# A change to a kernel

A Trainium2 kernel in Tile for eight cores. Each change is traced through the code before it is run; then its result is given, and at the end why.

## The inputs

From the reference program:

~~~python
D_MODEL = 1024
BATCH = 1
SEQ = 512
DEPTH = 1
MLA_HEADS = 8
MLA_NOPE_DIM = 64
MLA_ROPE_DIM = 32
MLA_V_DIM = 64
MLA_Q_RANK = 256
MLA_KV_RANK = 128
MOBA_HEADS = 8
MOBA_HEAD_DIM = 64
MOBA_BLOCK = 256
MOBA_TOPK = 3
MOBA_Q_CHUNK = 32
D_FF = 4 * D_MODEL
ROPE_THETA = 10000.0
NORM_EPS = 1e-6
Q_BLOCK = 128
NEG_INF = -1e30
MLA_WIDTH = MLA_HEADS * MLA_V_DIM
MOBA_WIDTH = MOBA_HEADS * MOBA_HEAD_DIM
MIX_WIDTH = MLA_WIDTH + MOBA_WIDTH
IN_COLS = MLA_Q_RANK + MLA_KV_RANK + MLA_ROPE_DIM + 3 * MOBA_WIDTH
kernel_name = 'hymba_mla_moba_sandwich_layer'
_drawn_inputs = setup_float32
def setup_float32(seed: int = 0) -> dict:
    key = jax.random.key(0)
    ks = jax.random.split(key, 14)
    def nrm(k, shape, scale):
        return jax.random.normal(k, shape, jnp.float32) * scale
    def gain(k, n):
        return 1.0 + 0.05 * jax.random.normal(k, (DEPTH, n), jnp.float32)
    return {
        'x': nrm(ks[0], (BATCH, SEQ, D_MODEL), 1.0),
        'attn_pre_g': gain(ks[1], D_MODEL),
        'w_in': nrm(ks[2], (DEPTH, D_MODEL, IN_COLS), D_MODEL ** -0.5),
        'mla_q_norm_g': gain(ks[3], MLA_Q_RANK),
        'w_mla_q_up': nrm(ks[4], (DEPTH, MLA_Q_RANK, MLA_HEADS * (MLA_NOPE_DIM + MLA_ROPE_DIM)), MLA_Q_RANK ** -0.5),
        'mla_kv_norm_g': gain(ks[5], MLA_KV_RANK),
        'w_mla_kv_up': nrm(ks[6], (DEPTH, MLA_KV_RANK, MLA_HEADS * (MLA_NOPE_DIM + MLA_V_DIM)), MLA_KV_RANK ** -0.5),
        'w_out': nrm(ks[7], (DEPTH, MIX_WIDTH, D_MODEL), MIX_WIDTH ** -0.5),
        'attn_post_g': gain(ks[8], D_MODEL),
        'mlp_pre_g': gain(ks[9], D_MODEL),
        'w_up': nrm(ks[10], (DEPTH, D_MODEL, D_FF), D_MODEL ** -0.5),
        'w_down': nrm(ks[11], (DEPTH, D_FF, D_MODEL), D_FF ** -0.5),
        'mlp_post_g': gain(ks[12], D_MODEL),
    }
def setup_float32(seed=0):
    import zlib
    import numpy as np
    out = dict(_drawn_inputs(seed))
    spreads = {}
    factors = {}
    for name, (base, spread) in spreads.items():
        noise = np.random.default_rng([zlib.crc32(name.encode()), seed]).standard_normal(out[name].shape)
        drawn = base * np.exp(spread * noise) if base else spread * noise
        out[name] = __import__('jax').numpy.asarray(drawn.astype(out[name].dtype))
    for name, factor in factors.items():
        out[name] = (out[name] * factor).astype(out[name].dtype)
    return out
def setup_inputs():
    return {k: jnp.asarray(v).astype(jnp.bfloat16) for k, v in setup_float32(0).items()}
~~~

## The kernel

This version passes the check below. Parts that the changes do not touch are left out, as marked.

~~~python
import math
import ml_dtypes
import numpy as np
import concourse.bass as bass
from concourse import mybir
BF = mybir.dt.bfloat16
F32 = mybir.dt.float32
ACT = mybir.ActivationFunctionType
ALU = mybir.AluOpType
AX = mybir.AxisListType
GROUPS = [list(range(8))]
EPS = 1e-6
S, D = 512, 1024
def input_shard_spec():
    eight = ("core_a", "core_b", "hbm")
    return {
        "x": (None, eight, None),
        "w_mla_q_up": (None, None, eight),
        "w_mla_kv_up": (None, None, eight),
        "w_up": (None, None, eight),
        "w_down": (None, eight, None),
    }
def _tables():
    bf = ml_dtypes.bfloat16
    pos = np.arange(S, dtype=np.float32)
    def angles(half):
        inv = (1.0 / (np.float32(10000.0) ** (np.arange(half, dtype=np.float32) / np.float32(half)))).astype(np.float32)
        return pos[:, None] * inv[None, :]
    a64 = angles(32)
    a32 = angles(16)
    cs = np.concatenate([np.cos(a64).T, np.sin(a64).T], axis=1)
    tabm = np.concatenate([np.cos(a32)[:, np.arange(32) % 16].T, np.sin(a32)[:, np.arange(32) % 16].T], axis=0).astype(bf)
    sel = np.zeros((128, 64), np.float32)
    for k in range(128):
        for e in range(2):
            sel[k, 32 * e + 16 * e + k % 16] = 1.0
    pa = np.arange(128)
    pair = ((pa[:, None] % 32 == pa[None, :] % 32) / 1024.0).astype(np.float32)
    hsel = np.zeros((4, 128), np.float32)
    hsel[pa // 32, pa] = 1.0
    hrows = np.zeros((128, 128), np.float32)
    hrows[0:4] = hsel
    tabs = np.concatenate([sel, hrows, pair], axis=1).astype(bf)
    kr = np.zeros((8, 64, 64), np.float32)
    for r in range(8):
        for t in range(64):
            tok = 64 * r + t
            c, s = np.cos(a32[tok]), np.sin(a32[tok])
            kr[r, t] = np.concatenate([c, c, -s, s])
    return cs.astype(bf), tabs, tabm, kr
def kernel(tc, ins, outs):
    nc = tc.nc
    PE, DVE, SC, GP, SP = nc.tensor, nc.vector, nc.scalar, nc.gpsimd, nc.sync
    ET = mybir.EngineType
# ... lines 55 to 59 left out
    def low():
        return nc.allow_low_precision(reason="sums of 256 squares, accumulated in fp32, rounded once as matmul operands")
    def after(inst, earlier):
        tc.add_manual_dep(
            inst.ins,
            earlier.ins.name,
            mybir.DependencyInfo(mybir.DependencyClass.Sync, mybir.DependencyReason.DATA),
            reason="keep the DMA engines free for the exchange",
        )
    with tc.sbuf_pool(name="sb", bufs=1) as sb, tc.psum_pool(name="ps", bufs=7) as ps, tc.psum_pool(
        name="pw", bufs=1
    ) as pw:
        def T(name, shape, dt=BF):
            return sb.tile(shape, dt, name=name)
        def bank(dt=F32):
            return ps.tile([128, 1024 if dt == BF else 512], dt, name="bank", tag="bank")
        uTo = T("uTo", [128, 8, 64])
        uTg = [T(f"uTg{i}", [128, 4, 512]) for i in range(2)]
        cTo = T("cTo", [128, 4, 64])
        cTg = [T("cTg0", [128, 8, 2, 64]), T("cTg1", [128, 512])]
        kT = [T(f"kT{h}", [128, 512]) for h in range(2)]
        mixT = T("mixT", [128, 8, 64])
        mixR = T("mixR", [128, 8, 64])
        u2To = T("u2To", [128, 2, 2, 4, 32])
        u2Tg = [T(f"u2Tg{i}", [128, 8, (2, 2, 4, 4, 4)[i], 32]) for i in range(5)]
        yP = [T(f"yP{i}", [128, 1024]) for i in range(4)]
        yR = [T(f"yR{i}", [128, 1024]) for i in range(4)]
        oB = [T(f"oB{i}", [128, 256]) for i in range(3)]
        oG = [T(f"oG{i}", [(32, 16, 16)[i], 8, 1024]) for i in range(3)]
        shared = [uTg[0], uTg[1], *cTg, kT[0], mixR, *u2Tg, *yR, *oG]
        wt = T("wt", [128, 512])
        wps = pw.tile([128, 512], F32, name="wps")
        def warm(n, cols=512):
            for _ in range(n):
                PE.matmul(wps[:, 0:cols], wt[:, 0:128], wt[:, 0:cols], start=True, stop=True)
        with (
            tc.collective(replica_groups=GROUPS, shared_outs=[t[:] for t in shared], sems=30) as cc,
            tc.manual_schedule(engines={ET.PE, ET.SP, ET.Pool}),
        ):
            sems = iter(cc.sems)
            def exchange(dst, src, **pattern):
                sem = next(sems)
                inc = cc.remote_dma_broadcast_einops(dst, src, remote_sem=sem, **pattern)
                trigger = cc.last_trigger
                cc.wait_inc(sem, inc, acquire=[dst])
                return trigger
# ... lines 106 to 111 left out
            g8 = T("g8", [8, 128])
            SP.dma_start(out=g8[:], in_=ins["attn_pre_g"][0].rearrange("(k p) -> k p", p=128))
            SP.dma_start(out=wlat[:, 4:8], in_=w_in[:, 4:8, 0:416])
            SC.preload_act_table_set("natural_log_exp_and_others")
            ones = T("ones", [128, 128])
            DVE.memset(ones[:], 1.0)
            zeros = T("zeros", [128, 128])
            DVE.memset(zeros[:], 0.0)
            def select(dst, src, pattern, base, step, op, fill):
                GP.affine_select(
                    out=dst, in_=src, pattern=pattern, compare_op=op, fill=fill, base=base, channel_multiplier=step
                )
            ident_t = T("ident", [128, 128])
            ident = ident_t[:]
            select(ident, ones[:], [[-1, 128]], 0, 1, ALU.is_equal, 0.0)
            pid_gp = GP.partition_id()
            krt = T("krt", [64, 64], F32)
            GP.dma_start(out=krt[:], in_=kr_d[bass.ds(pid_gp, 1), :, :])
            rot_t = T("rot", [128, 128])
            rotm = rot_t[:]
            rot4 = rotm.rearrange("p (b h i) -> p b h i", b=2, h=2)
            zero4 = zeros[:].rearrange("p (b h i) -> p b h i", b=2, h=2)
            select(rot4[:, :, 0], zero4[:, :, 0], [[-64, 2], [-1, 32]], -32, 1, ALU.not_equal, -1.0)
            select(rot4[:, :, 1], zero4[:, :, 1], [[-64, 2], [-1, 32]], 0, 1, ALU.not_equal, 1.0)
            pid = SP.partition_id()
            gl = T("gl", [4, 128])
            DVE.memset(gl[:], 1.0)
# ... lines 139 to 160 left out
            def rsq(name, ms, lo=0, hi=128, power=-0.5, bias=None):
                ln = sb.tile([128, 1], F32, name=f"ln_{name}")
                SC.activation(ln[lo:hi], ms, ACT.Ln, bias=epst[lo:hi] if bias is None else bias)
                r = sb.tile([128, 1], F32, name=f"r_{name}")
                SC.activation(r[lo:hi], ln[lo:hi], ACT.Exp, scale=power)
                return r
# ... lines 167 to 180 left out
            for i in range(2):
# ... lines 182 to 186 left out
                sent_u = DVE.tensor_tensor(
                    uTo[:, 4 * i : 4 * i + 4],
                    tp[:, 0:256].rearrange("p (k t) -> p k t", k=4),
                    gT0[:, 4 * i : 4 * i + 4].unsqueeze(2).broadcast_to([128, 4, 64]),
                    ALU.mult,
                )
                exchange(
                    uTg[i][:].rearrange("p k (r t) -> p k r t", r=8), uTo[:, 4 * i : 4 * i + 4], repeat="R p k t -> S p k R t"
                )
            mask_n_t = T("mask_n", [128, 128])
            mask_n = mask_n_t[:]
            select(mask_n, zeros[:], [[-1, 128]], 0, 1, ALU.is_ge, -1e30)
            GP.memset(kT[1][64:65, :], 0.0)
            GP.memset(qT[1][64:65, :], 0.0)
            for h in range(2):
                GP.memset(va[h][:, :, 64:65], 1.0)
            wqu = T("wqu", [128, 2, 128])
            first = SP.dma_start(out=wqu[:, :, 0:96], in_=ins["w_mla_q_up"][0].rearrange("(k p) c -> p k c", p=128))
            after(first, sent_u)
            wkvu = T("wkvu", [128, 128])
            SP.dma_start(out=wkvu[:], in_=ins["w_mla_kv_up"][0])
            tabs = T("tabs", [128, 320])
            SP.dma_start(out=wv[:, 0:3], in_=w_in[:, 0:3, bass.ds(pid * 64 + 1440, 64)])
            sel = [tabs[:, 0:32], tabs[:, 32:64]]
            hsel, pair = tabs[0:4, 64:192], tabs[:, 192:320]
            gpost = T("gpost", [4, 768])
            SP.dma_start(out=gpost[:, 0:256], in_=ins["attn_post_g"][0].rearrange("(c f) -> c f", c=4))
            SP.dma_start(out=gpost[:, 256:512], in_=ins["mlp_pre_g"][0].rearrange("(c f) -> c f", c=4))
            SP.dma_start(out=gpost[:, 512:768], in_=ins["mlp_post_g"][0].rearrange("(c f) -> c f", c=4))
            lps, lps2 = bank(), bank()
            for i in range(2):
                for k in range(4 * i, 4 * i + 4):
# ... lines 219 to 251 left out
            qps = bank()
            def project_qk(lo, hi):
                for k in range(lo, hi):
                    PE.matmul(qps[:], wqk[:, k, :], uTg[k // 4][:, k % 4, :], start=k == 0, stop=k == 7)
# ... lines 256 to 277 left out
            t2 = T("t2", [128, 512])
            tabm = T("tabm", [128, 512])
            after(SP.dma_start(out=tabm[64:128, :], in_=tabm_d[:, :]), sent_c)
            SP.dma_start(out=wv[:, 3:8], in_=w_in[:, 3:8, bass.ds(pid * 64 + 1440, 64)])
            SP.dma_start(out=tabs[:], in_=tabs_d[:, :])
            wo = T("wo", [128, 8, 1024])
            wo_d = ins["w_out"][0].rearrange("(t r p) d -> t p r d", t=2, p=64)
            for i in range(2):
                for t in range(2):
                    SP.dma_start(out=wo[64 * t : 64 * t + 64, 4 * i : 4 * i + 4], in_=wo_d[t, :, 4 * i : 4 * i + 4])
                if i == 0:
                    xo = T("xo", [128, 2, 256])
                    for c in range(4):
                        SP.dma_start(
                            out=xo[32 * c : 32 * c + 32], in_=ins["x"][0].rearrange("(e t) (c f) -> c t e f", e=2, c=4)[c]
                        )
            wup = T("wup", [128, 8, 512])
            wdn = T("wdn", [128, 4, 1024])
            wup_d = ins["w_up"][0].rearrange("(k p) c -> p k c", p=128)
            wdn_d = ins["w_down"][0].rearrange("(k p) c -> p k c", p=128)
            SP.dma_start(out=wup[:, 0:4], in_=wup_d[:, 0:4])
            after(GP.tensor_scalar(wqu[:, :, 96:112], wqu[:, :, 80:96], -1.0, None, ALU.mult), sent_c)
            after(GP.tensor_copy(wqu[:, :, 112:128], wqu[:, :, 64:80]), sent_c)
            class Head:
                def __init__(self, h):
                    self.h = h
                    self.rows = (128, 65)[h]
                    self.nm = T(f"nm{h}", [128, 4], F32)
                    self.rec = T(f"rec{h}", [128, 4], F32)
                    self.dm = T(f"dm{h}", [128, 4, 128])
                    self.pT = {}
                    self.o, self.p, self.where, self.whereT = {}, {}, {}, {}
                def scores(self, tiles):
                    h, n_, b, off = self.h, self.rows, bank(), 0
                    for i in tiles:
                        n = 128 * (i + 1)
                        s_ = self.where[i] = b[:, off : off + n]
                        PE.matmul(s_, qT[h][0:n_, n - 128 : n], kT[h][0:n_, 0:n], start=True, stop=False)
                        PE.matmul(s_[:, n - 128 : n], ident, mask_n, start=False, stop=True)
                        off += n
                def scoresT(self, tiles):
                    h, n_, b, off = self.h, self.rows, bank(), 0
                    for i in tiles:
                        q = slice(128 * i, 128 * i + 128)
                        s_ = self.whereT[i] = b[:, off : off + 128 * (i + 1)].rearrange("p (j q) -> p j q", q=128)
                        for j in range(i + 1):
                            PE.matmul(
                                s_[:, j], kT[h][0:n_, 128 * j : 128 * j + 128], qT[h][0:n_, q], start=off == j == 0, stop=False
                            )
                        PE.matmul(s_[:, i], mask_n, ident, start=False, stop=False)
                        off += 128 * (i + 1)
                def maximum(self, i):
                    DVE.tensor_reduce(self.nm[:, i : i + 1], self.where[i], AX.X, ALU.max, negate=True)
                def diagonal(self, i):
                    DVE.tensor_scalar(self.dm[:, i], ident, self.nm[:, i : i + 1], None, ALU.mult)
                def probsT(self, i):
                    rhs = self.dm[:, i].unsqueeze(1).broadcast_to([128, i + 1, 128])
                    PE.matmul(self.whereT[i], ones[:], rhs, start=False, stop=True)
                    self.pT[i] = T(f"pT{i}", [128, i + 1, 128])
                    SC.activation(self.pT[i][:], self.whereT[i], ACT.Exp)
                def probs(self, i):
                    p = self.p[i] = T(f"p{self.h}{i}", [128, i + 1, 128])
                    SC.activation(
                        p[:], self.where[i].rearrange("p (j k) -> p j k", k=128), ACT.Exp, bias=self.nm[:, i : i + 1]
                    )
                def transpose(self, lo, hi):
                    b, off = bank(BF), 0
                    for i in range(lo, hi):
                        for j in range(i + 1):
                            PE.transpose(b[:, off : off + 128], self.p[i][:, j], ident)
                            off += 128
                    t, off = T(f"pTt{lo}", [128, off]), 0
                    for i in range(lo, hi):
                        self.pT[i] = t[:, off : off + 128 * (i + 1)].rearrange("p (j q) -> p j q", q=128)
                        off += 128 * (i + 1)
                    return t[:], b[:, 0:off]
                def values(self, lo, hi):
                    b = bank()
                    for i in range(lo, hi):
                        for j in range(i + 1):
                            PE.matmul(
                                b[:, 65 * (i - lo) : 65 * (i - lo) + 65], self.pT[i][:, j], va[self.h][:, j, :], start=j == 0, stop=j == i
                            )
                    self.o[lo] = b[:, 0 : 65 * (hi - lo)].rearrange("p (i d) -> p i d", d=65)
                def normalise(self, lo, hi):
                    h = self.h
                    DVE.reciprocal(self.rec[:, lo:hi].unsqueeze(2), self.o[lo][:, :, 64:65])
                    DVE.tensor_tensor(
                        on[:, lo:hi, 64 * h : 64 * h + 64],
                        self.o[lo][:, :, 0:64],
                        self.rec[:, lo:hi].unsqueeze(2).broadcast_to([128, hi - lo, 64]),
                        ALU.mult,
                    )
            on = T("on", [128, 4, 128])
            def mix(lo, hi):
                b = bank(BF)
                for i in range(lo, hi):
                    PE.transpose(b[:, 128 * (i - lo) : 128 * (i - lo) + 128], on[:, i, :], ident)
                return mixT[:, 2 * lo : 2 * hi, :], b[:, 0 : 128 * (hi - lo)].rearrange("p (s t) -> p s t", t=64)
            def evac(pair):
                return SC.activation(*pair, ACT.Copy)
            moba, mla = Head(1), Head(0)
            def project_v(ks):
                for k in ks:
                    for r in range(4):
                        PE.matmul(
                            vps[:, 64 * r : 64 * r + 64],
                            uTg[k // 4][:, k % 4, 128 * r : 128 * r + 128],
                            wv[:, k, :],
                            start=k == r == 0,
                            stop=k == 7 and r == 3,
                        )
            with tc.manual_schedule(engines={ET.DVE, ET.Activation}):
                SC.activation(qraw[:], qps[:], ACT.Copy)
                DVE.tensor_tensor(t1[:], qraw[:], cosq[:], ALU.mult)
                GP.tensor_tensor(t2[:, 256:512], qraw[:, 256:512], sinq[:, 256:512], ALU.mult)
                DVE.tensor_tensor(t2[:, 0:256], qraw[:, 0:256], sinq[:, 0:256], ALU.mult)
                mq, mk, mv, rps, vps = bank(), bank(), bank(), bank(), bank()
                for k in range(2):
                    PE.matmul(mq[:], wqu[:, k, :], cTg[0][:, :, k, :], start=k == 0, stop=k == 1)
                PE.matmul(mk[0:64, :], wkvu[:, 0:64], cTg[1][:], start=True, stop=True)
                SC.activation(qT[0][:], mq[:], ACT.Copy, scale=scale[0])
                SC.activation(kT[0][0:64, :], mk[0:64, :], ACT.Copy)
                DVE.tensor_tensor(qT[0][64:128, :], qT[0][64:128, :], tabm[64:128, :], ALU.mult)
                for r in range(4):
                    PE.matmul(
                        mv[:, 64 * r : 64 * r + 64],
                        cTg[1][:, 128 * r : 128 * r + 128],
                        wkvu[:, 64:128],
                        start=r == 0,
                        stop=r == 3,
                    )
                DVE.tensor_copy(va[0][:, :, 0:64], mv[:, 0:256].rearrange("p (q d) -> p q d", q=4))
                project_v(range(3))
                PE.matmul(rps[:], ident, t1[:], start=True, stop=False)
                PE.matmul(rps[:], rotm, t2[:], start=False, stop=True)
                mla.scores((1,))
                mla.scores((3,))
                mla.scores((2, 0))
                SC.activation(qT[1][0:64, :], rps[0:64, :], ACT.Copy, scale=scale[1])
                SC.activation(kT[1][0:64, :], rps[64:128, :], ACT.Copy)
                project_v(range(3, 8))
                for tiles in ((1,), (3,), (2, 0)):
                    for i in tiles:
                        mla.maximum(i)
                    for i in tiles:
                        mla.probs(i)
                moba.scores((3,))
                moba.scores((2,))
                moba.scores((1, 0))
                moba.maximum(3)
                moba.maximum(2)
                moba.diagonal(3)
                moba.maximum(1)
                moba.diagonal(2)
                moba.maximum(0)
                moba.diagonal(1)
                moba.diagonal(0)
                DVE.tensor_copy(va[1][:, :, 0:64], vps[:, 0:256].rearrange("p (q d) -> p q d", q=4))
                moba.scoresT((3,))
                moba.scoresT((2,))
                evac(mla.transpose(3, 4))
                evac(mla.transpose(0, 3))
                moba.probsT(3)
                moba.scoresT((1,))
                moba.scoresT((0,))
                moba.probsT(2)
                moba.probsT(1)
                moba.probsT(0)
                mla.values(0, 4)
                mla.normalise(0, 4)
                moba.values(1, 4)
                moba.normalise(1, 4)
                moba.values(0, 1)
                moba.normalise(0, 1)
                evac(mix(1, 4))
                sent_m = DVE.tensor_copy(*mix(0, 1))
            exchange(mixR[:], mixT[:], rearrange="R p S t -> S p R t")
            g_rows = T("g_rows", [128, 768])
            for i, n in ((0, 512), (512, 256)):
                gps = bank()
                PE.matmul(gps[:, 0:n], hsel, gpost[:, i : i + n], start=True, stop=True)
                after(SC.activation(g_rows[:, i : i + n], gps[:, 0:n], ACT.Copy), sent_m)
            gg = T("gg", [128, 256])
            GP.tensor_tensor(gg[:], g_rows[:, 0:256], g_rows[:, 256:512], ALU.mult)
            xg = T("xg", [128, 2, 256])
            for e in range(2):
                GP.tensor_tensor(xg[:, e], xo[:, e], g_rows[:, 256:512], ALU.mult)
            after(SP.dma_start(out=wup[:, 4:8], in_=wup_d[:, 4:8]), sent_m)
            SP.dma_start(out=wdn[:, 0:2], in_=wdn_d[:, 0:2])
            warm(5)
            ss1 = T("ss1", [128, 2])
            ss2 = T("ss2", [128, 2])
            r2 = T("r2", [128, 2], F32)
# ... lines 472 to 474 left out
            def project_out(e, between=None):
                yps = bank()
                for r in range(8):
                    for c in range(4):
                        PE.matmul(
                            yps[32 * c : 32 * c + 32, 0:256],
                            mixR[:, r, 32 * e : 32 * e + 32],
                            wo[:, r, 256 * c : 256 * c + 256],
                            start=r == 0,
                            stop=r == 7,
# ... lines 485 to 494 left out
            def norm(e):
                mps = bank()
                PE.matmul(mps[:, 0:1], pair, ss1[:, e : e + 1], start=True, stop=True)
                r1[e] = rsq(f"1{e}", mps[:, 0:1])
            def residual(e, between):
                r = r1[e]
                for j in range(2):
# ... lines 502 to 515 left out
                    else:
                        exchange(u2Tg[2 * e + j + 1][:], u2To[:, e, j], repeat="R p c t -> S p R c t")
                    if j == 0:
                        between()
                after(DVE.tensor_tensor(tp1[:, e], ty[e][:, 0:256], g_rows[:, 0:256], ALU.mult), evac)
                if e == 0:
                    after(SP.dma_start(out=wdn[:, 2:4], in_=wdn_d[:, 2:4]), evac)
                after(DVE.scalar_tensor_tensor(h1[:, e], tp1[:, e], r[:], xo[:, e], ALU.mult, ALU.add), evac)
                with low():
                    SC.activation(junk[:, 0:256], h1[:, e], ACT.Square, accum_out=ss2[:, e : e + 1])
# ... lines 526 to 531 left out
            def u2(e, j, c):
                return u2Tg[c // 2][:, :, c % 2, :] if e == j == 0 else u2Tg[2 * e + j + 1][:, :, c, :]
            def up(e, f, z, js, cs=range(4), between=None):
                for j in js:
                    if j == 1 and between is not None:
                        between()
                    for c in cs:
                        PE.matmul(
                            z[:, 0:256],
                            wup[:, 2 * c + j, 128 * f : 128 * f + 128],
                            u2(e, j, c).rearrange("p r (i a) -> p i r a", i=2),
                            start=j == c == 0,
                            stop=j == 1 and c == 3,
                        )
            def relu2(e, f, z):
                relu = T(f"relu{e}{f}", [128, 256], F32)
                SC.activation(relu[:], z[:, 0:256], ACT.Relu)
                DVE.scalar_tensor_tensor(aT[:, f, e], z[:, 0:256], 0.0, relu[:], ALU.max, ALU.mult)
            def down(q, h, between=None):
                c = slice(512 * h, 512 * h + 512)
                def tokens(f):
                    return aT[:, f, q // 2, 128 * (q % 2) : 128 * (q % 2) + 128]
# ... lines 554 to 580 left out
            class Last:
                def __init__(self, n, e, quarters):
                    self.n, self.e, self.quarters = n, e, quarters
                def reduce(self, i):
                    if i == self.quarters[0]:
                        self.ps = bank()
                    for c in range(4):
                        PE.matmul(
                            self.ps[32 * c : 32 * c + 32, 0:256],
                            sel[i],
                            yR[2 * self.e + i][:, 256 * c : 256 * c + 256],
                            start=i == self.quarters[0],
                            stop=i == self.quarters[-1],
                            tile_position=(0, 32 * c),
                        )
                def squares(self):
                    e = self.e
                    self.ss = T(f"ssf{self.n}", [128, 1])
                    self.t = T(f"tf{self.n}", [128, 256], F32)
                    with tc.high_priority(), low():
                        SC.activation(
                            junk[:, 0:256], self.ps[:, 0:256], ACT.Square, scale=r2[:, e : e + 1], accum_out=self.ss[:]
                        )
                        DVE.scalar_tensor_tensor(
                            self.t[:], self.ps[:, 0:256], r2[:, e : e + 1], g_rows[:, 512:768], ALU.mult, ALU.mult
                        )
                def send(self):
                    n, e = self.n, self.e
                    with tc.high_priority():
                        mps = bank()
                        PE.matmul(mps[:, 0:1], pair, self.ss[:], start=True, stop=True)
                        r = rsq(f"f{n}", mps[:, 0:1])
                        DVE.scalar_tensor_tensor(oB[n][:], self.t[:], r[:], h1[:, e], ALU.mult, ALU.add)
                def gather(self):
                    n, lo, rows = self.n, 16 * self.quarters[0], 16 * len(self.quarters)
                    for c in range(4):
                        p = slice(32 * c + lo, 32 * c + lo + rows)
                        exchange(oG[n][:, :, 256 * c : 256 * c + 256], oB[n][p, :], repeat="R p f -> S p R f")
                def store(self, queues, behind=None):
                    lo, rows = 16 * self.quarters[0], 16 * len(self.quarters)
                    for i, queue in enumerate(queues):
                        cols = slice(512 * i, 512 * i + 512)
                        d = queue.dma_start(out=ov[self.e][lo : lo + rows, :, cols], in_=oG[self.n][:, :, cols])
                        if behind is not None and i == 1:
                            after(d, behind)
# ... lines 626 to 671 left out
~~~

## The check

Each version is built for the chip and then run in the instruction-level simulator with its race detector on. The run must end, and the outputs must be finite and agree with the reference within bounds. A version can fail by a data race, a semaphore race, a deadlock, NaN or inf, wrong values, a read of memory that it has not written, or a refusal by the build. The simulator fills memory that was never written with NaN and refuses most reads of bytes that still belong to an earlier tile. Tile gives a tile its slot at its first write; tiles of one tag take their slots in the order in which the code first writes them, while other ready work may be reordered; a deadlock over slots is found when the kernel is built. The race detector takes semaphore waits and drains, with what follows from them, as order. Queue order serves between TensorE's matmuls and transposes, except in the row-tile case below; on another engine it does not order a compute instruction's write after an earlier compute instruction's read, whatever the distance. It also counts as data races, when nothing orders them, two engines on one PSUM bank and 32-partition quadrant, reads included; two matmuls from different row tiles of one tiling mode into one bank and quadrant; and two Pool instructions in which different Q7 cores both read or both write the same 16 partitions, the cores being counted from each operand's start partition. A wait on an engine's compute instruction covers its earlier compute instructions. Most reads of SBUF or PSUM bytes last written under another tensor's name are refused, padding included.

## Change 1, to the kernel above

~~~diff
--- before.py
+++ after.py
@@ -29,18 +29,15 @@
     a64 = angles(32)
     a32 = angles(16)
     cs = np.concatenate([np.cos(a64).T, np.sin(a64).T], axis=1)
-    tabm = np.concatenate([np.cos(a32)[:, np.arange(32) % 16].T, np.sin(a32)[:, np.arange(32) % 16].T], axis=0).astype(bf)
+    tabm = np.concatenate([np.cos(a32)[:, np.arange(32) % 16].T, np.sin(a32)[:, np.arange(32) % 16].T], axis=0)
+    tabm = tabm.reshape(64, 8, 2, 32).transpose(0, 2, 1, 3).reshape(64, 512).astype(bf)
     sel = np.zeros((128, 64), np.float32)
     for k in range(128):
         for e in range(2):
             sel[k, 32 * e + 16 * e + k % 16] = 1.0
     pa = np.arange(128)
     pair = ((pa[:, None] % 32 == pa[None, :] % 32) / 1024.0).astype(np.float32)
-    hsel = np.zeros((4, 128), np.float32)
-    hsel[pa // 32, pa] = 1.0
-    hrows = np.zeros((128, 128), np.float32)
-    hrows[0:4] = hsel
-    tabs = np.concatenate([sel, hrows, pair], axis=1).astype(bf)
+    tabs = np.concatenate([sel, pair], axis=1).astype(bf)
     kr = np.zeros((8, 64, 64), np.float32)
     for r in range(8):
         for t in range(64):
@@ -78,15 +75,15 @@
         cTo = T("cTo", [128, 4, 64])
         cTg = [T("cTg0", [128, 8, 2, 64]), T("cTg1", [128, 512])]
         kT = [T(f"kT{h}", [128, 512]) for h in range(2)]
-        mixT = T("mixT", [128, 8, 64])
-        mixR = T("mixR", [128, 8, 64])
+        mixT = [T(f"mixT{e}", [128, 8, 32]) for e in range(2)]
+        mixR = [T(f"mixR{e}", [128, 8, 32]) for e in range(2)]
         u2To = T("u2To", [128, 2, 2, 4, 32])
         u2Tg = [T(f"u2Tg{i}", [128, 8, (2, 2, 4, 4, 4)[i], 32]) for i in range(5)]
         yP = [T(f"yP{i}", [128, 1024]) for i in range(4)]
         yR = [T(f"yR{i}", [128, 1024]) for i in range(4)]
         oB = [T(f"oB{i}", [128, 256]) for i in range(3)]
         oG = [T(f"oG{i}", [(32, 16, 16)[i], 8, 1024]) for i in range(3)]
-        shared = [uTg[0], uTg[1], *cTg, kT[0], mixR, *u2Tg, *yR, *oG]
+        shared = [uTg[0], uTg[1], *cTg, kT[0], *mixR, *u2Tg, *yR, *oG]
         wt = T("wt", [128, 512])
         wps = pw.tile([128, 512], F32, name="wps")
         def warm(n, cols=512):
@@ -115,7 +112,7 @@
             SC.preload_act_table_set("natural_log_exp_and_others")
             ones = T("ones", [128, 128])
             DVE.memset(ones[:], 1.0)
-            zeros = T("zeros", [128, 128])
+            zeros = T("zeros", [128, 256])
             DVE.memset(zeros[:], 0.0)
             def select(dst, src, pattern, base, step, op, fill):
                 GP.affine_select(
@@ -130,7 +127,7 @@
             rot_t = T("rot", [128, 128])
             rotm = rot_t[:]
             rot4 = rotm.rearrange("p (b h i) -> p b h i", b=2, h=2)
-            zero4 = zeros[:].rearrange("p (b h i) -> p b h i", b=2, h=2)
+            zero4 = zeros[:, 0:128].rearrange("p (b h i) -> p b h i", b=2, h=2)
             select(rot4[:, :, 0], zero4[:, :, 0], [[-64, 2], [-1, 32]], -32, 1, ALU.not_equal, -1.0)
             select(rot4[:, :, 1], zero4[:, :, 1], [[-64, 2], [-1, 32]], 0, 1, ALU.not_equal, 1.0)
             pid = SP.partition_id()
@@ -193,9 +190,11 @@
                 exchange(
                     uTg[i][:].rearrange("p k (r t) -> p k r t", r=8), uTo[:, 4 * i : 4 * i + 4], repeat="R p k t -> S p k R t"
                 )
-            mask_n_t = T("mask_n", [128, 128])
-            mask_n = mask_n_t[:]
-            select(mask_n, zeros[:], [[-1, 128]], 0, 1, ALU.is_ge, -1e30)
+            mask = [T(f"mask{e}", [128, 256]) for e in range(2)]
+            for e in range(2):
+                for r in range(4):
+                    p = slice(32 * r, 32 * r + 32)
+                    select(mask[e][p, :], zeros[p, :], [[-1, 256]], 64 * r + 32 * e, 1, ALU.is_ge, -1e30)
             GP.memset(kT[1][64:65, :], 0.0)
             GP.memset(qT[1][64:65, :], 0.0)
             for h in range(2):
@@ -205,14 +204,10 @@
             after(first, sent_u)
             wkvu = T("wkvu", [128, 128])
             SP.dma_start(out=wkvu[:], in_=ins["w_mla_kv_up"][0])
-            tabs = T("tabs", [128, 320])
+            tabs = T("tabs", [128, 192])
             SP.dma_start(out=wv[:, 0:3], in_=w_in[:, 0:3, bass.ds(pid * 64 + 1440, 64)])
             sel = [tabs[:, 0:32], tabs[:, 32:64]]
-            hsel, pair = tabs[0:4, 64:192], tabs[:, 192:320]
-            gpost = T("gpost", [4, 768])
-            SP.dma_start(out=gpost[:, 0:256], in_=ins["attn_post_g"][0].rearrange("(c f) -> c f", c=4))
-            SP.dma_start(out=gpost[:, 256:512], in_=ins["mlp_pre_g"][0].rearrange("(c f) -> c f", c=4))
-            SP.dma_start(out=gpost[:, 512:768], in_=ins["mlp_post_g"][0].rearrange("(c f) -> c f", c=4))
+            pair = tabs[:, 64:192]
             lps, lps2 = bank(), bank()
             for i in range(2):
                 for k in range(4 * i, 4 * i + 4):
@@ -280,22 +275,32 @@
             after(SP.dma_start(out=tabm[64:128, :], in_=tabm_d[:, :]), sent_c)
             SP.dma_start(out=wv[:, 3:8], in_=w_in[:, 3:8, bass.ds(pid * 64 + 1440, 64)])
             SP.dma_start(out=tabs[:], in_=tabs_d[:, :])
+            g_rows = T("g_rows", [128, 768])
             wo = T("wo", [128, 8, 1024])
+            xo = T("xo", [128, 2, 256])
             wo_d = ins["w_out"][0].rearrange("(t r p) d -> t p r d", t=2, p=64)
-            for i in range(2):
+            def load_wo(i):
                 for t in range(2):
                     SP.dma_start(out=wo[64 * t : 64 * t + 64, 4 * i : 4 * i + 4], in_=wo_d[t, :, 4 * i : 4 * i + 4])
-                if i == 0:
-                    xo = T("xo", [128, 2, 256])
-                    for c in range(4):
-                        SP.dma_start(
-                            out=xo[32 * c : 32 * c + 32], in_=ins["x"][0].rearrange("(e t) (c f) -> c t e f", e=2, c=4)[c]
-                        )
+            def load_gain(i, name):
+                for c in range(4):
+                    SP.dma_start(
+                        out=g_rows[32 * c : 32 * c + 32, 256 * i : 256 * i + 256],
+                        in_=ins[name][:, 256 * c : 256 * c + 256].broadcast_to([32, 256]),
+                    )
+            load_wo(0)
+            for c in range(4):
+                SP.dma_start(
+                    out=xo[32 * c : 32 * c + 32], in_=ins["x"][0].rearrange("(e t) (c f) -> c t e f", e=2, c=4)[c]
+                )
+            load_gain(0, "attn_post_g")
+            load_gain(1, "mlp_pre_g")
+            load_wo(1)
             wup = T("wup", [128, 8, 512])
             wdn = T("wdn", [128, 4, 1024])
             wup_d = ins["w_up"][0].rearrange("(k p) c -> p k c", p=128)
             wdn_d = ins["w_down"][0].rearrange("(k p) c -> p k c", p=128)
-            SP.dma_start(out=wup[:, 0:4], in_=wup_d[:, 0:4])
+            SP.dma_start(out=wup[:, 0:2], in_=wup_d[:, 0:2])
             after(GP.tensor_scalar(wqu[:, :, 96:112], wqu[:, :, 80:96], -1.0, None, ALU.mult), sent_c)
             after(GP.tensor_copy(wqu[:, :, 112:128], wqu[:, :, 64:80]), sent_c)
             class Head:
@@ -304,79 +309,71 @@
                     self.rows = (128, 65)[h]
                     self.nm = T(f"nm{h}", [128, 4], F32)
                     self.rec = T(f"rec{h}", [128, 4], F32)
-                    self.dm = T(f"dm{h}", [128, 4, 128])
-                    self.pT = {}
-                    self.o, self.p, self.where, self.whereT = {}, {}, {}, {}
-                def scores(self, tiles):
-                    h, n_, b, off = self.h, self.rows, bank(), 0
-                    for i in tiles:
-                        n = 128 * (i + 1)
-                        s_ = self.where[i] = b[:, off : off + n]
-                        PE.matmul(s_, qT[h][0:n_, n - 128 : n], kT[h][0:n_, 0:n], start=True, stop=False)
-                        PE.matmul(s_[:, n - 128 : n], ident, mask_n, start=False, stop=True)
-                        off += n
-                def scoresT(self, tiles):
-                    h, n_, b, off = self.h, self.rows, bank(), 0
-                    for i in tiles:
-                        q = slice(128 * i, 128 * i + 128)
-                        s_ = self.whereT[i] = b[:, off : off + 128 * (i + 1)].rearrange("p (j q) -> p j q", q=128)
-                        for j in range(i + 1):
-                            PE.matmul(
-                                s_[:, j], kT[h][0:n_, 128 * j : 128 * j + 128], qT[h][0:n_, q], start=off == j == 0, stop=False
-                            )
-                        PE.matmul(s_[:, i], mask_n, ident, start=False, stop=False)
-                        off += 128 * (i + 1)
-                def maximum(self, i):
-                    DVE.tensor_reduce(self.nm[:, i : i + 1], self.where[i], AX.X, ALU.max, negate=True)
-                def diagonal(self, i):
-                    DVE.tensor_scalar(self.dm[:, i], ident, self.nm[:, i : i + 1], None, ALU.mult)
-                def probsT(self, i):
-                    rhs = self.dm[:, i].unsqueeze(1).broadcast_to([128, i + 1, 128])
-                    PE.matmul(self.whereT[i], ones[:], rhs, start=False, stop=True)
-                    self.pT[i] = T(f"pT{i}", [128, i + 1, 128])
-                    SC.activation(self.pT[i][:], self.whereT[i], ACT.Exp)
-                def probs(self, i):
-                    p = self.p[i] = T(f"p{self.h}{i}", [128, i + 1, 128])
+                    self.p = {(e, g): T(f"p{h}{e}{g}", [128, 256 * (g + 1)]) for e in range(2) for g in range(2)}
+                    self.pT = [T(f"pT{h}{e}", [128, 6, 128]) for e in range(2)]
+                    self.s, self.o = {}, {}
+                    for g in range(2):
+                        GP.memset(self.p[0, g][:, 256 * g + 224 : 256 * g + 256], 0.0)
+                @staticmethod
+                def keys(e, g):
+                    return 256 * g + 224 + 32 * e
+                def scores(self, e, g):
+                    h, n_, b, n = self.h, self.rows, bank(), self.keys(e, g)
+                    q = slice(256 * e + 128 * g, 256 * e + 128 * g + 128)
+                    PE.matmul(b[:, 0:n], qT[h][0:n_, q], kT[h][0:n_, 0:n], start=True, stop=False)
+                    PE.matmul(b[:, 256 * g : n], ident, mask[e][:, 0 : n - 256 * g], start=False, stop=True)
+                    self.s[e, g] = b[:, 0:n]
+                def maximum(self, e, g):
+                    i = 2 * e + g
+                    DVE.tensor_reduce(self.nm[:, i : i + 1], self.s[e, g], AX.X, ALU.max, negate=True)
+                def probs(self, e, g):
+                    i = 2 * e + g
                     SC.activation(
-                        p[:], self.where[i].rearrange("p (j k) -> p j k", k=128), ACT.Exp, bias=self.nm[:, i : i + 1]
+                        self.p[e, g][:, 0 : self.keys(e, g)], self.s[e, g], ACT.Exp, bias=self.nm[:, i : i + 1]
                     )
-                def transpose(self, lo, hi):
-                    b, off = bank(BF), 0
-                    for i in range(lo, hi):
-                        for j in range(i + 1):
-                            PE.transpose(b[:, off : off + 128], self.p[i][:, j], ident)
-                            off += 128
-                    t, off = T(f"pTt{lo}", [128, off]), 0
-                    for i in range(lo, hi):
-                        self.pT[i] = t[:, off : off + 128 * (i + 1)].rearrange("p (j q) -> p j q", q=128)
-                        off += 128 * (i + 1)
-                    return t[:], b[:, 0:off]
-                def values(self, lo, hi):
+                def transpose(self, e):
+                    b = bank(BF)[:, 0:768].rearrange("p (j q) -> p j q", q=128)
+                    for j in range(6):
+                        g, k = (0, j) if j < 2 else (1, j - 2)
+                        PE.transpose(b[:, j], self.p[e, g][:, 128 * k : 128 * k + 128], ident)
+                    return self.pT[e][:], b
+                def values(self, e):
                     b = bank()
-                    for i in range(lo, hi):
-                        for j in range(i + 1):
-                            PE.matmul(
-                                b[:, 65 * (i - lo) : 65 * (i - lo) + 65], self.pT[i][:, j], va[self.h][:, j, :], start=j == 0, stop=j == i
-                            )
-                    self.o[lo] = b[:, 0 : 65 * (hi - lo)].rearrange("p (i d) -> p i d", d=65)
-                def normalise(self, lo, hi):
+                    for j in range(6):
+                        g, k = (0, j) if j < 2 else (1, j - 2)
+                        PE.matmul(
+                            b[:, 65 * g : 65 * g + 65],
+                            self.pT[e][:, j],
+                            va[self.h][:, k, :],
+                            start=k == 0,
+                            stop=k == 2 * g + 1,
+                        )
+                    self.o[e] = b[:, 0:130].rearrange("p (g d) -> p g d", d=65)
+                def reciprocal(self, e):
+                    DVE.reciprocal(self.rec[:, 2 * e : 2 * e + 2].unsqueeze(2), self.o[e][:, :, 64:65])
+                def normalise(self, e):
                     h = self.h
-                    DVE.reciprocal(self.rec[:, lo:hi].unsqueeze(2), self.o[lo][:, :, 64:65])
                     DVE.tensor_tensor(
-                        on[:, lo:hi, 64 * h : 64 * h + 64],
-                        self.o[lo][:, :, 0:64],
-                        self.rec[:, lo:hi].unsqueeze(2).broadcast_to([128, hi - lo, 64]),
+                        on[e][:, :, 64 * h : 64 * h + 64],
+                        self.o[e][:, :, 0:64],
+                        self.rec[:, 2 * e : 2 * e + 2].unsqueeze(2).broadcast_to([128, 2, 64]),
                         ALU.mult,
                     )
-            on = T("on", [128, 4, 128])
-            def mix(lo, hi):
+            on = [T(f"on{e}", [128, 2, 128]) for e in range(2)]
+            def mix(e):
                 b = bank(BF)
-                for i in range(lo, hi):
-                    PE.transpose(b[:, 128 * (i - lo) : 128 * (i - lo) + 128], on[:, i, :], ident)
-                return mixT[:, 2 * lo : 2 * hi, :], b[:, 0 : 128 * (hi - lo)].rearrange("p (s t) -> p s t", t=64)
+                for g in range(2):
+                    PE.transpose(b[:, 128 * g : 128 * g + 128], on[e][:, g, :], ident)
+                return mixT[e][:], b[:, 0:256].rearrange("p (s t) -> p s t", t=32)
+            def halves(t):
+                return t.rearrange("p (e r i) -> p e r i", e=2, r=8)
+            def cores(t):
+                return t.rearrange("p (r e i) -> p e r i", e=2, r=8)
             def evac(pair):
                 return SC.activation(*pair, ACT.Copy)
             moba, mla = Head(1), Head(0)
+            gg = T("gg", [128, 256])
+            xg = T("xg", [128, 2, 256])
             def project_v(ks):
                 for k in ks:
                     for r in range(4):
@@ -392,11 +389,11 @@
                 DVE.tensor_tensor(t1[:], qraw[:], cosq[:], ALU.mult)
                 GP.tensor_tensor(t2[:, 256:512], qraw[:, 256:512], sinq[:, 256:512], ALU.mult)
                 DVE.tensor_tensor(t2[:, 0:256], qraw[:, 0:256], sinq[:, 0:256], ALU.mult)
-                mq, mk, mv, rps, vps = bank(), bank(), bank(), bank(), bank()
+                mq, mk, mv, rps = bank(), bank(), bank(), bank()
                 for k in range(2):
                     PE.matmul(mq[:], wqu[:, k, :], cTg[0][:, :, k, :], start=k == 0, stop=k == 1)
                 PE.matmul(mk[0:64, :], wkvu[:, 0:64], cTg[1][:], start=True, stop=True)
-                SC.activation(qT[0][:], mq[:], ACT.Copy, scale=scale[0])
+                SC.activation(halves(qT[0][:]), cores(mq[:]), ACT.Copy, scale=scale[0])
                 SC.activation(kT[0][0:64, :], mk[0:64, :], ACT.Copy)
                 DVE.tensor_tensor(qT[0][64:128, :], qT[0][64:128, :], tabm[64:128, :], ALU.mult)
                 for r in range(4):
@@ -408,64 +405,63 @@
                         stop=r == 3,
                     )
                 DVE.tensor_copy(va[0][:, :, 0:64], mv[:, 0:256].rearrange("p (q d) -> p q d", q=4))
-                project_v(range(3))
                 PE.matmul(rps[:], ident, t1[:], start=True, stop=False)
                 PE.matmul(rps[:], rotm, t2[:], start=False, stop=True)
-                mla.scores((1,))
-                mla.scores((3,))
-                mla.scores((2, 0))
-                SC.activation(qT[1][0:64, :], rps[0:64, :], ACT.Copy, scale=scale[1])
+                mla.scores(0, 0)
+                mla.scores(0, 1)
+                SC.activation(halves(qT[1][0:64, :]), cores(rps[0:64, :]), ACT.Copy, scale=scale[1])
                 SC.activation(kT[1][0:64, :], rps[64:128, :], ACT.Copy)
+                for g in range(2):
+                    mla.maximum(0, g)
+                    mla.probs(0, g)
+                vps = bank()
+                project_v(range(3))
+                mla.scores(1, 0)
+                mla.maximum(1, 0)
+                moba.scores(0, 0)
+                moba.scores(0, 1)
+                for g in range(2):
+                    moba.maximum(0, g)
+                    moba.probs(0, g)
+                DVE.tensor_copy(*mla.transpose(0))
                 project_v(range(3, 8))
-                for tiles in ((1,), (3,), (2, 0)):
-                    for i in tiles:
-                        mla.maximum(i)
-                    for i in tiles:
-                        mla.probs(i)
-                moba.scores((3,))
-                moba.scores((2,))
-                moba.scores((1, 0))
-                moba.maximum(3)
-                moba.maximum(2)
-                moba.diagonal(3)
-                moba.maximum(1)
-                moba.diagonal(2)
-                moba.maximum(0)
-                moba.diagonal(1)
-                moba.diagonal(0)
-                DVE.tensor_copy(va[1][:, :, 0:64], vps[:, 0:256].rearrange("p (q d) -> p q d", q=4))
-                moba.scoresT((3,))
-                moba.scoresT((2,))
-                evac(mla.transpose(3, 4))
-                evac(mla.transpose(0, 3))
-                moba.probsT(3)
-                moba.scoresT((1,))
-                moba.scoresT((0,))
-                moba.probsT(2)
-                moba.probsT(1)
-                moba.probsT(0)
-                mla.values(0, 4)
-                mla.normalise(0, 4)
-                moba.values(1, 4)
-                moba.normalise(1, 4)
-                moba.values(0, 1)
-                moba.normalise(0, 1)
-                evac(mix(1, 4))
-                sent_m = DVE.tensor_copy(*mix(0, 1))
-            exchange(mixR[:], mixT[:], rearrange="R p S t -> S p R t")
-            g_rows = T("g_rows", [128, 768])
-            for i, n in ((0, 512), (512, 256)):
-                gps = bank()
-                PE.matmul(gps[:, 0:n], hsel, gpost[:, i : i + n], start=True, stop=True)
-                after(SC.activation(g_rows[:, i : i + n], gps[:, 0:n], ACT.Copy), sent_m)
-            gg = T("gg", [128, 256])
+                SC.activation(va[1][:, :, 0:64], vps[:, 0:256].rearrange("p (q d) -> p q d", q=4), ACT.Copy)
+                mla.scores(1, 1)
+                mla.maximum(1, 1)
+                mla.probs(1, 0)
+                mla.probs(1, 1)
+                DVE.tensor_copy(*moba.transpose(0))
+                mla.values(0)
+                mla.reciprocal(0)
+                mla.normalise(0)
+                moba.values(0)
+                moba.reciprocal(0)
+                moba.normalise(0)
+                sent_m = evac(mix(0))
+                exchange(mixR[0][:], mixT[0][:], rearrange="R p S t -> S p R t")
+                after(SP.dma_start(out=wup[:, 2:4], in_=wup_d[:, 2:4]), sent_m)
+                SP.dma_start(out=wup[:, 4:6], in_=wup_d[:, 4:6])
+                moba.scores(1, 0)
+                moba.scores(1, 1)
+                for g in range(2):
+                    moba.maximum(1, g)
+                    moba.probs(1, g)
+                DVE.tensor_copy(*mla.transpose(1))
+                mla.values(1)
+                mla.reciprocal(1)
+                mla.normalise(1)
+                pT = moba.transpose(1)
+                DVE.tensor_copy(*pT)
+                moba.values(1)
+                moba.reciprocal(1)
+                moba.normalise(1)
+                sent_m = evac(mix(1))
+                exchange(mixR[1][:], mixT[1][:], rearrange="R p S t -> S p R t")
+                after(SP.dma_start(out=wup[:, 6:8], in_=wup_d[:, 6:8]), sent_m)
+                load_gain(2, "mlp_post_g")
             GP.tensor_tensor(gg[:], g_rows[:, 0:256], g_rows[:, 256:512], ALU.mult)
-            xg = T("xg", [128, 2, 256])
             for e in range(2):
                 GP.tensor_tensor(xg[:, e], xo[:, e], g_rows[:, 256:512], ALU.mult)
-            after(SP.dma_start(out=wup[:, 4:8], in_=wup_d[:, 4:8]), sent_m)
-            SP.dma_start(out=wdn[:, 0:2], in_=wdn_d[:, 0:2])
-            warm(5)
             ss1 = T("ss1", [128, 2])
             ss2 = T("ss2", [128, 2])
             r2 = T("r2", [128, 2], F32)
@@ -478,7 +474,7 @@
                     for c in range(4):
                         PE.matmul(
                             yps[32 * c : 32 * c + 32, 0:256],
-                            mixR[:, r, 32 * e : 32 * e + 32],
+                            mixR[e][:, r, :],
                             wo[:, r, 256 * c : 256 * c + 256],
                             start=r == 0,
                             stop=r == 7,
@@ -519,7 +515,8 @@
                         between()
                 after(DVE.tensor_tensor(tp1[:, e], ty[e][:, 0:256], g_rows[:, 0:256], ALU.mult), evac)
                 if e == 0:
-                    after(SP.dma_start(out=wdn[:, 2:4], in_=wdn_d[:, 2:4]), evac)
+                    after(SP.dma_start(out=wdn[:, 0:2], in_=wdn_d[:, 0:2]), evac)
+                    SP.dma_start(out=wdn[:, 2:4], in_=wdn_d[:, 2:4])
                 after(DVE.scalar_tensor_tensor(h1[:, e], tp1[:, e], r[:], xo[:, e], ALU.mult, ALU.add), evac)
                 with low():
                     SC.activation(junk[:, 0:256], h1[:, e], ACT.Square, accum_out=ss2[:, e : e + 1])
~~~

### Trace

1. Hunks in order.
 - `_tables`: `tabm` columns reordered to (e, r, i); `hsel` rows dropped, so `tabs` is 192 wide.
 - `mixT`, `mixR` become two tiles of [128, 8, 32] each; `shared` lists both.
 - `zeros` becomes 256 wide; `zero4` uses its first 128 columns.
 - `mask_n` becomes `mask[0..1]`, [128, 256], built by eight Pool selects on 32-partition slices.
 - `tabs` slices move; `gpost` goes.
 - `g_rows` is loaded by broadcasting DMAs; `wo`, `xo`, `wup` loads are rearranged.
 - `Head` is rewritten: `p`, keys/scores/maximum/probs per (e, g), `pT` and transpose/values per e; the `scoresT` path goes.
 - `on`, `mix` are per half; `halves`, `cores` are new views; `gg`, `xg` are declared earlier.
 - The attention sequence has new bank order, two mix exchanges, and SP loads inside the inner block.
 - `hsel` matmuls and `warm(5)` go; `project_out` reads `mixR[e]`; `wdn[:, 0:2]` is loaded in `residual`.

2. Query order. `halves` views the destination as (e r i), `cores` views the source as (r e i), r = 8, e = 2, i = 32. Token 64r+32e+i lands in column 256e+32r+i. First: token 0 to column 0. Middle: token 96 (r=1, e=1) to 288. Last: token 511 to 511. `tabm.reshape(64, 8, 2, 32).transpose(0, 2, 1, 3)` gives the same column order, so `qT[0][64:128] * tabm[64:128]` matches column by column. Both views have partition plus three free dimensions with equal counts, legal for a ScalarE read of fp32 PSUM and a bf16 SBUF write. For `qT[1]` the rotation is done in token order in `rps` first, so permuting afterwards is right.

3. Do `keys` and the mask agree? Group (e, g), row p holds token 64(4g+p//32)+32e+p%32. The largest is 256g+192+32e+31, and `keys` is 256g+224+32e: 224, 480, 256, 512, each one more than the largest token. Keys below 256g are all allowed, since the least token is 256g+32e. In the diagonal part key offset k is allowed when k ≤ 64(p//32)+32e+p%32. The select has base 64r+32e, multiplier 1 and step -1, `is_ge`, fill -1e30, which gives that condition if the channel counts from the slice's start. An engine instruction carries a start address and a number of channels, which fits counting from the start; the Trainium skill does not say it for this instruction. The matmul takes `mask[e][:, 0 : n - 256 * g]`, width 224 or 256, onto `b[:, 256 * g : n]`, the same width.

4. Pool cores on the new slices. `select(mask[e][p, :], zeros[p, :], ...)` at r=1 starts at partition 32, so core 0 handles 32–47. The `rot` selects earlier read `zeros` on 128 partitions, where core 2 handles 32–47. Is that an unordered pair of different cores? By the check's wording it could count, with no data dependency between two reads to force a wait. The printed passing code holds the write form: the 128-partition select of `mask_n` (core 4 on 64–79) then `GP.memset(kT[1][64:65, :], 0.0)` (core 0 on 64–79) with no shared tile. So a pair of this sort is either ordered by the builder or not flagged for distinct bytes. The new pair of reads shares bytes, which that evidence does not fully cover. Left as a risk, not a finding.

5. Probability tiles. `p[0, g]` is 256(g+1) wide; the activation writes 0:224 or 0:480, and `GP.memset(self.p[0, g][:, 256 * g + 224 : 256 * g + 256], 0.0)` writes the last 32. For e=1 the activation writes 256 or 512, the full tile. `transpose` reads 128k blocks: j=0,1 from g=0; j=2..5 are k=0..3 of g=1. Every column read is written. The six transposes use 768 of 1024 bf16 columns of one bank, with an even, aligned run of 128 each.

6. `values`: j=0 start, j=1 stop for g=0 in columns 0:65; j=2 start and j=5 stop for g=1 in 65:130. Does the second `start` harm the first group? It clears bits, not data, and g=0 is finished. `va[h][:, k, :]` is key tile k in token order, and `p` columns are in token order. Column 64 is the ones column, so it is the sum of the probabilities; padded zeros add nothing.

7. Bank slots, seven. Order: mq, mk, mv, rps, s00, s01, vps, mla s10, moba s00, moba s01, mla T0, mla s11, moba T0, values, values, mix0, moba s10, s11, T1, values, T1, values, mix1. At vps the readers of `qps`, mq, mk, mv, rps, s00 and s01 are all written earlier in the code. Then vps and mla s10 stay live while moba s00, s01 and T0 pass: at most five. At mla s11 the vps reader (`SC.activation(va[1]...`) already stands. Every slot needed is freed by instructions earlier in program order, even under strict rotation (values(0) reuses vps). No cycle.

8. `project_v` split 0..2 and 3..7 around other banks: `start` only at k==r==0, the other columns find clear bits and overwrite, and no other matmul touches that bank. ScalarE and VectorE share score banks, but `probs` needs `nm` from `maximum`, so their reads are ordered. `vps` is read by ScalarE alone, after PE's stop.

9. Mix. `on[e][:, g, :]` transposed gives column 128g+p = 32(4g+p//32)+p%32, so s = destination core, t = i with t=32. `rearrange="R p S t -> S p R t"` delivers core S its 32 tokens 64S+32e+i per source R, and `mixR[e][:, r, :]` is what `mixR[:, r, 32e:32e+32]` was. Separate tiles for e=0 and e=1 mean the second exchange rewrites nothing that `project_out` reads.

10. Semaphores: `cc` has 30. Exchanges: uTg 2, mix now 2, u2Tg 5, oG 12, making 21. The latent ones (cTg0, cTg1, kT[0], probably 3) and those of `down` (at least one for each of the four `yR`) are left out; about 28. Exhaustion would need seven or more in `down`; undecided by the print. Each exchange still takes its own semaphore, so no shared count. A core waits for mixR[0] only after its own send stands in code, so peers waiting on each other do not form a cycle.

11. Loads. `ins[name][:, 256c:256c+256].broadcast_to([32, 256])` is [1,256] repeated on the source, which is permitted; it writes partitions 32c..32c+31, the rows `hsel` gave. Columns 0:512 are loaded before `gg` and `xg`; 512:768 before `squares`. `wup` is loaded 0:2, 2:4, 4:6, 6:8, complete. `wdn` 0:2 and 2:4 come in `residual(0)`; `down` is partly left out, but data waits guard its reads. On SP the waits on `sent_m` stand after `wo`, `xo`, `tabs` and `wv`, which attention and `project_out` need, so none is blocked.

12. Names removed: `hsel`, `gpost`, `mask_n`, the old `Head` methods and `zeros[:]` at width 128 have no printed reader left. `sent_m` gets the value returned by `evac`, an instruction. New storage is about 12 KiB against a similar amount removed (`dm`, the old `p` and `pT`).

13. Weighing: layouts, masks, banks and waits trace clean. The riskiest new access is `zeros[p, :]` at partition 32 and above by Pool core 0, closed only by the comparable memset pair; next come the count of semaphores in unseen lines and the slice-relative channel number. None is certain to fail. The forecast is a pass.

Verdict before the run: it passes the check (chance of passing: 77 in 100).

### Result

The version passed the check.

## Why change 1 passed

A near version read memory that it had not written, or went out of bounds:

~~~text
concourse.bass_interp.WorkerFailure: Worker process crashed during simulation: 1 (exit code 1), 2 (exit code 1), 4 (exit code 1), 6 (exit code 1), 7 (exit code 1)
Worker 1 raised RuntimeError: Attempt to read data for sbuf tensor qT1_185 (id: 54) accessed memory that's partially uninitialized
(The other workers' errors are in this exception's `raised`, and on stderr.)
~~~

From that version to this one:

~~~diff
--- before.py
+++ after.py
@@ -410,4 +410,5 @@
                 mla.scores(0, 0)
                 mla.scores(0, 1)
+                SC.activation(halves(qT[1][0:64, :]), cores(rps[0:64, :]), ACT.Copy, scale=scale[1])
                 SC.activation(kT[1][0:64, :], rps[64:128, :], ACT.Copy)
                 for g in range(2):
~~~

The place where this version could most easily have broken is the operand `qT[h][0:n_, q]` of `moba.scores`. For h=1, `n_` is 65.

Row 64 comes from `GP.memset(qT[1][64:65, :], 0.0)`. Rows 0 to 63 have one printed writer, `SC.activation(halves(qT[1][0:64, :]), cores(rps[0:64, :]), ACT.Copy, scale=scale[1])`. It follows the two `rps` matmuls and precedes `moba.scores(0, 0)`.

The near version differs only by lacking that line. Its message names `qT1_185` as "partially uninitialized": row 64 was written and the 64 rows above it were not. The reading instruction is not named. It is likely the first `moba.scores` matmul, since `kT[1][0:64, :]` was still filled.

The deciding rule, taken from the check, is that a version can fail by a read of memory that it has not written. Tile orders a read after a write that stands before it in the code; it cannot supply a missing one.

The line must also permute. `halves` and `cores` send token 64r+32e+i to column 256e+32r+i, and `scores` then takes columns 256e+128g to 256e+128g+127. The four slices cover all 512 columns, so a complete write of rows 0 to 63 is what every group needs.

The trace in hindsight. The forecast was right. Step 2 came nearest to the deciding line: it checked the permuted write of `qT[1]`. It never listed who writes rows 0 to 64 before `moba.scores`, which is what the near version breaks. 

Step 4's doubt, two Pool reads of `zeros` by different cores, is settled for the checker alone; whether a wait orders them is not shown, and the chip is not settled. The same goes for step 3's reading of `affine_select` from the slice's start.

Step 10's total of about 28 semaphores rested on left-out lines; the build shows that 30 were enough. Recounted, step 12's new attention tiles (`p` and `pT`) are 12288 bytes per partition and the removed ones (`dm`, the old `p` and `pT`) 9728, so its "similar amount" is loose by 2560 bytes.

To carry over. When an attention rewrite changes how a query tile is evacuated from PSUM, list the writers of every partition row that the score matmul reads, a separately memset row included, and check that each stands before the first read.
